# Third key/value page buffer for the sample attention, with the first pass's low-index promotion moved later

A Trainium2 kernel in raw Bass, reviewed for correctness before it was run.

## The reference

~~~python
import math
import jax, jax.numpy as jnp
from jax import lax
import numpy as np
D_MODEL = 1024
BATCH = 1
SEQ = 1024
DEPTH = 1
DEC_BATCH = 8
DEC_SEQ = 4
PAST_LEN = 256
PAGE_SIZE = 128
N_META = 16
ATT_WIDTH = D_MODEL // 2
POOL_WIDTH = D_MODEL - ATT_WIDTH
N_ATT_HEADS = 4
HEAD_DIM = ATT_WIDTH // N_ATT_HEADS
QK_DIM = HEAD_DIM // 2
ROPE_DIM = QK_DIM // 4
ROPE_THETA = 500000.0
POOL_WINDOWS = (2, 4, 8, 16)
N_POOL_GROUPS = len(POOL_WINDOWS)
POOL_GROUP_DIM = POOL_WIDTH // N_POOL_GROUPS
POOL_STATE = max(POOL_WINDOWS) - 1
IN_WIDTH = 3 * ATT_WIDTH + POOL_WIDTH
N_KEYS = 128
N_EXPERTS = N_KEYS * N_KEYS
PEER_HEADS = 8
PEER_QDIM = 256
PEER_HALF = PEER_QDIM // 2
PEER_TOPK = 16
PEER_BLOCK = 128
Q_BLOCK = 128
EPS = 1e-6
NEG = -1e30
kernel_name = 'hymba_diffattn_pool_peer_step'
def rmsnorm(x, g):
    xf = x.astype(jnp.float32)
    y = xf * lax.rsqrt(jnp.mean(xf * xf, axis=-1, keepdims=True) + EPS)
    return (y * g.astype(jnp.float32)).astype(x.dtype)
def rope(x, pos):
    inv = ROPE_THETA ** (-jnp.arange(0, ROPE_DIM, 2, dtype=jnp.float32) / ROPE_DIM)
    ang = pos.astype(jnp.float32)[:, None] * inv[None, :]
    cos = jnp.cos(ang)[:, None, None, :]
    sin = jnp.sin(ang)[:, None, None, :]
    xr = x[..., :ROPE_DIM].astype(jnp.float32)
    x1, x2 = xr[..., :ROPE_DIM // 2], xr[..., ROPE_DIM // 2:]
    rot = jnp.concatenate([x1 * cos - x2 * sin, x2 * cos + x1 * sin], axis=-1)
    return jnp.concatenate([rot.astype(x.dtype), x[..., ROPE_DIM:]], axis=-1)
def diff_attn(q, k, v, q_pos, k_pos, lam):
    s = jnp.einsum('bqhcd,bkhcd->bchqk', q, k).astype(jnp.float32) * (QK_DIM ** -0.5)
    mask = k_pos[None, :] <= q_pos[:, None]
    s = jnp.where(mask, s, NEG)
    p = jax.nn.softmax(s, axis=-1)
    a = p[:, 0] - lam * p[:, 1]
    return jnp.einsum('bhqk,bkhd->bqhd', a.astype(v.dtype), v)
def attn_blocks(q, k, v, pos, lam):
    B, T = q.shape[0], q.shape[1]
    nb = -(-T // Q_BLOCK)
    tp = nb * Q_BLOCK
    qp = jnp.pad(q, ((0, 0), (0, tp - T), (0, 0), (0, 0), (0, 0)))
    qpos = jnp.arange(tp)
    def blk(i):
        st = i * Q_BLOCK
        qb = lax.dynamic_slice_in_dim(qp, st, Q_BLOCK, axis=1)
        pb = lax.dynamic_slice_in_dim(qpos, st, Q_BLOCK)
        return diff_attn(qb, k, v, pb, pos, lam)
    o = lax.map(blk, jnp.arange(nb))
    o = jnp.moveaxis(o, 0, 1).reshape(B, tp, N_ATT_HEADS, HEAD_DIM)
    return o[:, :T]
def pool_mix(p, prev, pos, w_pool, b_pool, pool_scale):
    B, T, _ = p.shape
    ext = jnp.concatenate([prev.astype(p.dtype), p], axis=1)
    cz = jnp.pad(jnp.cumsum(ext.astype(jnp.float32), axis=1), ((0, 0), (1, 0), (0, 0)))
    means = []
    for g, w in enumerate(POOL_WINDOWS):
        c0, c1 = g * POOL_GROUP_DIM, (g + 1) * POOL_GROUP_DIM
        tot = cz[:, POOL_STATE + 1:POOL_STATE + 1 + T, c0:c1] - cz[:, POOL_STATE + 1 - w:POOL_STATE + 1 - w + T, c0:c1]
        cnt = jnp.minimum(pos + 1, w).astype(jnp.float32)[None, :, None]
        means.append(tot / cnt)
    d = (jnp.concatenate(means, axis=-1) - p.astype(jnp.float32)).astype(p.dtype)
    d = d.reshape(B, T, N_POOL_GROUPS, POOL_GROUP_DIM)
    y = jnp.einsum('btgc,gcd->btgd', d, w_pool) + b_pool
    y = y.reshape(B, T, POOL_WIDTH) * pool_scale
    return y, ext[:, -POOL_STATE:]
def peer(x, w_query, sub_keys, w_u, w_v):
    B, T, D = x.shape
    n = B * T
    nb = -(-n // PEER_BLOCK)
    xf = jnp.pad(x.reshape(n, D), ((0, nb * PEER_BLOCK - n), (0, 0))).reshape(nb, PEER_BLOCK, D)
    def blk(xb):
        q = (xb @ w_query).reshape(PEER_BLOCK, PEER_HEADS, 2, PEER_HALF)
        s = jnp.einsum('thcd,hcnd->thcn', q, sub_keys).astype(jnp.float32)
        sv, si = lax.top_k(s, PEER_TOPK)
        cand = (sv[:, :, 0, :, None] + sv[:, :, 1, None, :]).reshape(PEER_BLOCK, PEER_HEADS, PEER_TOPK * PEER_TOPK)
        cidx = (si[:, :, 0, :, None] * N_KEYS + si[:, :, 1, None, :]).reshape(PEER_BLOCK, PEER_HEADS, PEER_TOPK * PEER_TOPK)
        top, sel = lax.top_k(cand, PEER_TOPK)
        eidx = jnp.take_along_axis(cidx, sel, axis=-1)
        gate = jax.nn.softmax(top, axis=-1)
        a = jnp.einsum('td,thkd->thk', xb, w_u[eidx])
        a = jax.nn.gelu(a.astype(jnp.float32), approximate=False) * gate
        return jnp.einsum('thk,thkd->td', a.astype(xb.dtype), w_v[eidx])
    y = lax.map(blk, xf).reshape(nb * PEER_BLOCK, D)[:n]
    return y.reshape(B, T, D)
def hybrid_layer(x, pos, pool_prev, past_k, past_v, lam, lam_init, norm1_g, w_in, q_norm_g, k_norm_g,
                 subln_g, w_pool, b_pool, pool_scale, w_out, norm2_g, w_query, sub_keys, w_u, w_v):
    B, T, _ = x.shape
    h = rmsnorm(x, norm1_g)
    z = h @ w_in
    q, k, v, p = jnp.split(z, [ATT_WIDTH, 2 * ATT_WIDTH, 3 * ATT_WIDTH], axis=-1)
    q = rope(rmsnorm(q.reshape(B, T, N_ATT_HEADS, 2, QK_DIM), q_norm_g), pos)
    k = rope(rmsnorm(k.reshape(B, T, N_ATT_HEADS, 2, QK_DIM), k_norm_g), pos)
    v = v.reshape(B, T, N_ATT_HEADS, HEAD_DIM)
    if past_k is None:
        att = attn_blocks(q, k, v, pos, lam)
    else:
        n_past = past_k.shape[1]
        k_all = jnp.concatenate([past_k.astype(k.dtype), k], axis=1)
        v_all = jnp.concatenate([past_v.astype(v.dtype), v], axis=1)
        att = diff_attn(q, k_all, v_all, pos, jnp.arange(n_past + T), lam)
    att = rmsnorm(att, subln_g) * (1.0 - lam_init)
    pool_y, pool_new = pool_mix(p, pool_prev, pos, w_pool, b_pool, pool_scale)
    x = x + jnp.concatenate([att.reshape(B, T, ATT_WIDTH), pool_y], axis=-1) @ w_out
    x = x + peer(rmsnorm(x, norm2_g), w_query, sub_keys, w_u, w_v)
    return x, k.reshape(B, T, N_ATT_HEADS, 2 * QK_DIM), v, pool_new
def setup_inputs(seed: int = 0) -> dict:
    key = jax.random.key(seed)
    ks = jax.random.split(key, 26)
    f32 = jnp.float32
    n_pages = PAST_LEN // PAGE_SIZE
    n_pool = (DEC_BATCH * n_pages * 5) // 4
    nrm = lambda k, s, sc: jax.random.normal(k, s, f32) * sc
    gain = lambda k, s: 1.0 + 0.05 * jax.random.normal(k, s, f32)
    perm = jax.random.permutation(ks[5], n_pool)[:DEC_BATCH * n_pages]
    return {
        'x_prompt': nrm(ks[0], (BATCH, SEQ, D_MODEL), 1.0),
        'x_sample': nrm(ks[1], (DEC_BATCH, DEC_SEQ, D_MODEL), 1.0),
        'cache_k': nrm(ks[2], (DEPTH, n_pool, PAGE_SIZE, N_ATT_HEADS, 2 * QK_DIM), 1.0),
        'cache_v': nrm(ks[3], (DEPTH, n_pool, PAGE_SIZE, N_ATT_HEADS, HEAD_DIM), 1.0),
        'state_pool': nrm(ks[4], (DEPTH, DEC_BATCH, POOL_STATE, POOL_WIDTH), 1.0),
        'page_table': perm.reshape(DEC_BATCH, n_pages).astype(jnp.int32),
        'meta_tokens': nrm(ks[6], (N_META, D_MODEL), 1.0),
        'norm1_g': gain(ks[7], (DEPTH, D_MODEL)),
        'w_in': nrm(ks[8], (DEPTH, D_MODEL, IN_WIDTH), D_MODEL ** -0.5),
        'q_norm_g': gain(ks[9], (DEPTH, QK_DIM)),
        'k_norm_g': gain(ks[10], (DEPTH, QK_DIM)),
        'lambda_q1': nrm(ks[11], (DEPTH, QK_DIM), 0.1),
        'lambda_k1': nrm(ks[12], (DEPTH, QK_DIM), 0.1),
        'lambda_q2': nrm(ks[13], (DEPTH, QK_DIM), 0.1),
        'lambda_k2': nrm(ks[14], (DEPTH, QK_DIM), 0.1),
        'subln_g': gain(ks[15], (DEPTH, HEAD_DIM)),
        'w_pool': nrm(ks[16], (DEPTH, N_POOL_GROUPS, POOL_GROUP_DIM, POOL_GROUP_DIM), POOL_GROUP_DIM ** -0.5),
        'b_pool': nrm(ks[17], (DEPTH, N_POOL_GROUPS, POOL_GROUP_DIM), 0.02),
        'pool_scale': gain(ks[18], (DEPTH, POOL_WIDTH)),
        'w_out': nrm(ks[19], (DEPTH, D_MODEL, D_MODEL), D_MODEL ** -0.5),
        'norm2_g': gain(ks[20], (DEPTH, D_MODEL)),
        'w_query': nrm(ks[21], (DEPTH, D_MODEL, PEER_HEADS * PEER_QDIM), D_MODEL ** -0.5),
        'sub_keys': nrm(ks[22], (DEPTH, PEER_HEADS, 2, N_KEYS, PEER_HALF), PEER_HALF ** -0.5),
        'w_u': nrm(ks[23], (DEPTH, N_EXPERTS, D_MODEL), D_MODEL ** -0.5),
        'w_v': nrm(ks[24], (DEPTH, N_EXPERTS, D_MODEL), 0.3),
    }
def reference(x_prompt, x_sample, cache_k, cache_v, state_pool, page_table, meta_tokens, norm1_g, w_in,
              q_norm_g, k_norm_g, lambda_q1, lambda_k1, lambda_q2, lambda_k2, subln_g, w_pool, b_pool,
              pool_scale, w_out, norm2_g, w_query, sub_keys, w_u, w_v):
    B = x_prompt.shape[0]
    DB, S = x_sample.shape[0], x_sample.shape[1]
    n_past = page_table.shape[1] * PAGE_SIZE
    xp = jnp.concatenate([jnp.broadcast_to(meta_tokens[None].astype(x_prompt.dtype), (B, N_META, D_MODEL)), x_prompt], axis=1)
    xs = x_sample
    pos_p = jnp.arange(xp.shape[1])
    pos_s = n_past + jnp.arange(S)
    pk, pv, pp, sk, sv, sp = [], [], [], [], [], []
    for l in range(DEPTH):
        lam_init = 0.8 - 0.6 * math.exp(-0.3 * l)
        lam = (jnp.exp(jnp.sum(lambda_q1[l].astype(jnp.float32) * lambda_k1[l].astype(jnp.float32)))
               - jnp.exp(jnp.sum(lambda_q2[l].astype(jnp.float32) * lambda_k2[l].astype(jnp.float32))) + lam_init)
        w = (norm1_g[l], w_in[l], q_norm_g[l], k_norm_g[l], subln_g[l], w_pool[l], b_pool[l], pool_scale[l],
             w_out[l], norm2_g[l], w_query[l], sub_keys[l], w_u[l], w_v[l])
        zero_prev = jnp.zeros((B, POOL_STATE, POOL_WIDTH), xp.dtype)
        xp, k_new, v_new, pool_new = hybrid_layer(xp, pos_p, zero_prev, None, None, lam, lam_init, *w)
        pk.append(k_new); pv.append(v_new); pp.append(pool_new)
        past_k = cache_k[l][page_table].reshape(DB, n_past, N_ATT_HEADS, 2, QK_DIM)
        past_v = cache_v[l][page_table].reshape(DB, n_past, N_ATT_HEADS, HEAD_DIM)
        xs, k_new, v_new, pool_new = hybrid_layer(xs, pos_s, state_pool[l], past_k, past_v, lam, lam_init, *w)
        sk.append(k_new); sv.append(v_new); sp.append(pool_new)
    y_prompt = xp[:, N_META:]
    y_sample = xs
    return (y_prompt, y_sample, jnp.stack(pk, 0), jnp.stack(pv, 0), jnp.stack(pp, 0),
            jnp.stack(sk, 0), jnp.stack(sv, 0), jnp.stack(sp, 0))
_drawn_inputs = setup_inputs
def setup_inputs(seed=0):
    import zlib
    import numpy as np
    out = dict(_drawn_inputs(seed))
    spreads = {}
    factors = {'b_pool': 3.407}
    for name, (base, spread) in spreads.items():
        noise = np.random.default_rng([zlib.crc32(name.encode()), seed]).standard_normal(out[name].shape)
        drawn = base * np.exp(spread * noise) if base else spread * noise
        out[name] = __import__('jax').numpy.asarray(drawn.astype(out[name].dtype))
    for name, factor in factors.items():
        out[name] = (out[name] * factor).astype(out[name].dtype)
    return out
~~~

## The kernel before

This version passed the check below.

Parts that the change does not touch are left out, as marked.

~~~python
import math
from contextlib import ExitStack
import concourse.bass as bass
from concourse import mybir
import numpy as np
F32 = mybir.dt.float32
BF16 = mybir.dt.bfloat16
I32 = mybir.dt.int32
U32 = mybir.dt.uint32
ALU = mybir.AluOpType
ACT = mybir.ActivationFunctionType
AX = mybir.AxisListType
P = 128
D = 1024
DC = D // P
ATT = 512
HEADS = 4
QK = 64
ROPE = QK // 4
HALF = ROPE // 2
INW = 3 * ATT + 512
META = 16
SEQ = 1024
SEQS = 8
NEW = 4
PAST = 256
PAGE = 128
PAGES = PAST // PAGE
TILES = 9
LAST = TILES - 1
TAIL = META + SEQ - LAST * P
ROWS8 = TAIL + SEQS * NEW
KEYS = LAST * P
KTW = KEYS + ROWS8
WINDOWS = (2, 4, 8, 16)
STATE = 15
PH = 8
NK = 128
TOPK = 16
GROUPS = 2 * PH
PICKS = PH * TOPK
NEXP = NK * NK
EPS = 1e-6
NEG = -1e30
LAM_INIT = 0.8 - 0.6 * math.exp(-0.3 * 0)
SLOTS = 5
GRP = 4
SW = PAST + ROWS8
FOLD = 64
ROWSF = FOLD + ROWS8
TOPU = 10
_SHORT = -PICKS % SLOTS
_LONG = (PICKS - _SHORT * (SLOTS - 1)) // SLOTS
SLOT = [s for i in range(_LONG + _SHORT) for s in range(SLOTS - 1 if 10 <= i < 10 + _SHORT else SLOTS)]
USE = [SLOT[:k + 1].count(SLOT[k]) for k in range(PICKS)]
EARLY = 1
class Plan:
    head0, headw = 1, 9
    scores, scale, exp = (0, 1, 2, 3), (3, 4), (5, 5)
    combine, flip, evac, values = (7, 8), (9, 10, 11), (10, 11, 11), (11, 12, 13, 14)
    att = head0 + HEADS * headw + 6
    squares, norm, flip_att = att + 1, att + 3, att + 4
    project = flip_att + 1
    x1 = project + 2 * DC
    flip_x1 = (x1 + 1, x1 + 2)
    r2 = x1 + 2
    route = x1 + 3
    take = (route + DC, route + 2 * DC, route + 3 * DC, route + 4 * DC)
    top = take[0] + 1
    gate = top + 4 * TOPU
    sample0, samplew = take[0], 20
    sample_out = sample0 + samplew * SEQS // GRP
    promote = PICKS - 10
    residual, x1n_free = 16, 24
    @classmethod
    def head(cls, k, at, h):
        return [i for i, a in enumerate(at) if k == cls.head0 + cls.headw * h + a]
class Counter:
    def __init__(self, eng):
        self.eng, self.count = eng, {}
    def __call__(self, sem, more=1):
        self.count[sem] = self.count.get(sem, 0) + more
# ... lines 83 to 87 left out
def build(nc, x, xT, g1T, w_in, gqk, cs, mt, mst, state, w_pool, b_poolT, scaleT, wqT, skT, g2T, g2b, lams,
          rows01, w_out, subT, mask, mext, msam, ktc, vc, pages, wuv, iota,
          y_all, k_all, v_all, p_last, state_old):
    with ExitStack() as ctx:
        def sb(name, n, dt=F32):
            return ctx.enter_context(nc.sbuf_tensor(name, [P, n], dt))
        def pb(name, n):
            return ctx.enter_context(nc.psum_tensor(name, [P, n], F32))
        def sem(name):
            return ctx.enter_context(nc.semaphore(name))
        sam_dram = nc.dram_tensor("sam_dram", [P, ATT], F32).ap()
        qp_dram = nc.dram_tensor("qp_dram", [TILES, P, 1024], F32).ap()
        big1 = sb("big1", 16384)
        big2 = sb("big2", 16384)
        KT = sb("KT", HEADS * KTW)
        V = sb("V", TILES * ATT)
# ... lines 104 to 122 left out
        sm = sb("sm", P)
        pt = sb("pt", SEQS * PAGES, I32)
        w_in_sb = big1[:, :].rearrange("p (q c n) -> p q c n", q=4, c=DC)
        wqT_sb = big1[:, :].rearrange("p (j n) -> p j n", j=GROUPS)
        w_out_sb = big1[:, 0:8192].rearrange("p (c n) -> p c n", c=DC)
        ring = [big1[:, 8192 + 2048 * i:8192 + 2048 * (i + 1)] for i in range(4)] + [slot5[:, :]]
        att = maskw
        w_route = big2[:, :].rearrange("p (c n) -> p c n", c=DC)
        KT3 = KT[:, :].rearrange("p (h n) -> p h n", h=HEADS)
        V3 = V[:, :].rearrange("p (t n) -> p t n", t=TILES)
        def part(lo, n):
            return big2[:, lo:lo + n]
        hxT = [part(0, 1024), part(1024, 1024)]
        hx = [part(2048, 1024), part(3072, 1024)]
# ... lines 137 to 143 left out
        hcs = [part(13824, ROPE), part(13840, ROPE)]
        hwp = part(13856, 512)
        hst = part(14368, 512)
        hmst = part(14880, 512)
        hrope = part(15392, 512)
        hg1 = part(15904, DC)
        e0, e1, aT, x1n = (work[:, a:a + 1024] for a in (0, 1024, 2048, 3072))
        scores = work[:, 0:2048].rearrange("p (g n) -> p g n", g=GROUPS)
        cand = work[:, 0:2048].rearrange("p (h n) -> p h n", h=PH)
        onehot = work[:, 0:2048].rearrange("p (h k j) -> p h k j", h=PH, k=TOPK)
        skT_sb = work[:, 0:2048].rearrange("p (j n) -> p j n", j=GROUPS)
        qT = qpw[:, 0:512].rearrange("p (h n) -> p h n", h=HEADS)
        pyT = qpw[:, 512:1024].rearrange("p (g n) -> p g n", g=HEADS)
        sv = qpw[:, 0:256].rearrange("p (g k) -> p g k", g=GROUPS)
        si = qpw[:, 256:512].bitcast(U32).rearrange("p (g k) -> p g k", g=GROUPS)
        sif = qpw[:, 512:768].rearrange("p (g k) -> p g k", g=GROUPS)
        tv = qpw[:, 768:896].rearrange("p (h k) -> p h k", h=PH)
        tpos = qpw[:, 896:1024].bitcast(U32).rearrange("p (h k) -> p h k", h=PH)
        mask_sb = maskw[:, :].bitcast(BF16)
        posa, posb, pick1, pick2 = (maskw[:, a:a + PICKS] for a in (0, 128, 256, 384))
        ex0, ex1, exT = ext[:, 0:ROWS8], ext[:, ROWS8:2 * ROWS8], ext[:, 2 * ROWS8:]
        QZ = diag[:, 0:P * (1 + HEADS)]
        AZ = ring[4][:, 0:P * (1 + 3 * HEADS)]
        PT = ring[4][:, P * (1 + 3 * HEADS):2 * D].rearrange("p (k n) -> p k n", k=3)
        Ps = h2c[:, 0:SW]
        msam_sb = [h2c[:, SW * g:SW * (g + 1)] for g in (1, 2)]
        sam_kv = [ring[3][:, 0:PAGES * 512], ring[3][:, PAGES * 512:]]
        sam_q = ring[2][:, 0:512].rearrange("p (h n) -> p h n", h=HEADS)
        sam_o = aT[:, 0:ATT]
        add_o = e1[:, ATT:2 * ATT]
        def col(i, n=1):
            return sm[:, i:i + n]
        ss1, rs1, ss16, rs16 = col(0), col(1), col(4, 16), col(20, 16)
        eps = col(36)
        coef = col(38, 4)
        nmx = col(42, 4)
        sums = col(46, 4)
        rc = col(50, 2)
        ss4, rs4 = col(52, 4), col(56, 4)
        ss2, rs2, r2 = col(60), col(61), col(62)
        gsum, grec = col(64, 8), col(72, 8)
        snm, ssum, src, scoef = col(80), col(81), col(82), col(83)
        lamt = col(84, 4)
        bpT, scT, g2c, subc, r01 = col(88, 4), col(92, 4), col(96, 8), col(104), col(106, 3)
        nm = col(110, 2)
        Y = pb("Y", 1024)
        S0 = pb("S0", 1024)
        S1 = pb("S1", 1024)
        T = pb("T", 512)
        O = pb("O", 512)
        S = [S0, S1]
        zbank = [Y[:, 0:512], Y[:, 512:1024], S0[:, 0:512], S0[:, 512:1024]]
        qTp, kTp = S1[:, 0:512], S1[:, 512:1024]
        dTp, pyp = T[:, :], O[:, :]
        sam_s, sam_y = Y[:, 0:SW], Y[:, 512:1024]
        route_bank = [S0[:, 0:512], S0[:, 512:1024], S1[:, 0:512], S1[:, 512:1024]]
        pe_own, act_own, dve_own, pool_own = sem("pe_own"), sem("act_own"), sem("dve_own"), sem("pool_own")
# ... lines 201 to 235 left out
        fold_ready, fold_free = sem("fold_ready"), sem("fold_free")
        folded = sem("folded")
        route_w = sem("route_w")
        wo_in, wo_ready = sem("wo_in"), sem("wo_ready")
        lam_ready, lam_done = sem("lam_ready"), sem("lam_done")
        a_over = sem("a_over")
        x1n_free = sem("x1n_free")
        mask_in = sem("mask_in")
        qp_in = sem("qp_in")
        x1_in = sem("x1_in")
        s_free = sem("s_free")
        s_ready = sem("s_ready")
        nm_ready, exp_ready = sem("nm_ready"), sem("exp_ready")
        a_ready, a_used = sem("a_ready"), sem("a_used")
        t_free, t_ready = sem("t_free"), sem("t_ready")
        t_evac = sem("t_evac")
        o_ready, o_free = sem("o_ready"), sem("o_free")
        att_raw = sem("att_raw")
        ss4_ready, rs4_ready = sem("ss4_ready"), sem("rs4_ready")
        att_ready = sem("att_ready")
        proj_ready = sem("proj_ready")
        x1_ready, x1_sq = sem("x1_ready"), sem("x1_sq")
        rs2_ready, r2_ready = sem("rs2_ready"), sem("r2_ready")
        route_ready, sc_ready = sem("route_ready"), sem("sc_ready")
        gexp_in, gexp_out = sem("gexp_in"), sem("gexp_out")
        kv_free = sem("kv_free")
        kv_in = [sem("kv_in0"), sem("kv_in1")]
        sam_in = sem("sam_in")
        sam_min, sam_exp, sam_a = sem("sam_min"), sem("sam_exp"), sem("sam_a")
        sam_store = sem("sam_store")
        add_free, add_in = sem("add_free"), sem("add_in")
        qz_ready, qz_free = sem("qz_ready"), sem("qz_free")
        pt_ready = sem("pt_ready")
        idx_lo, idx_hi = sem("idx_lo"), sem("idx_hi")
        slot_free = [sem(f"slot_free{s}") for s in range(SLOTS)]
        landed = [sem(f"landed{s}") for s in range(SLOTS)]
        dot_ready = sem("dot_ready")
        diag_ready = sem("diag_ready")
        y_ready = sem("y_ready")
        y_free = sem("y_free")
        y_store = sem("y_store")
        y_stored = sem("y_stored")
        x1n_read = sem("x1n_read")
        gate_ready = sem("gate_ready")
        block = ctx.enter_context(nc.Block())
        def tile_rows(t):
            return P if not isinstance(t, int) or t < LAST else ROWS8
        @block.sync
        def _(sp):
            n = Counter(sp)
            def head_load(t, par):
                sp.wait_ge(in_free, n(in_free))
                sp.dma_start(hxT[par], xT[t]).then_inc(xT_in[par], 16)
# ... lines 289 to 330 left out
                head_load(2 * j + 2, 0)
                head_store(2 * j + 1, 1)
                n.settle()
            for q in range(4):
                sp.wait_ge(w_in_free, n(w_in_free))
                sp.dma_start(wqT_sb[:, 4 * q:4 * q + 4, :], wqT[4 * q:4 * q + 4].rearrange("j p n -> p j n"))\
                    .then_inc(wq_in[q], 16)
            head_store(LAST, 0)
            sp.sem_inc(head_over, 1)
            def a_load(t):
                sp.wait_ge(a_over, n(a_over))
                sp.dma_start(mask_sb, mask[t]).then_inc(mask_in, 16)
                sp.dma_start(qpw[:, :], qp_dram[t]).then_inc(qp_in, 16)
            def x_load(t):
                sp.wait_ge(x1n_free, n(x1n_free))
                sp.dma_start(x1n, x[t]).then_inc(x1_in, 16)
            def sample_load():
                for g in range(SEQS // GRP):
                    sp.dma_start(msam_sb[g], msam[g]).then_inc(sam_in, 16)
                sp.dma_start(sam_q.rearrange("p h n -> p (h n)"), qp_dram[LAST][:, 0:512]).then_inc(sam_in, 16)
                for i in range(2 * SEQS):
                    g, what, b = i // (2 * GRP), (ktc, vc)[i // GRP % 2], i % GRP
                    sp.wait_ge(kv_free, n(kv_free))
                    for j in range(PAGES):
                        at = (GRP * g + b) * PAGES + j
                        page = sp.value_load(pt[0:1, at:at + 1], min_val=0, max_val=ktc.shape[0] - 1)
                        sp.dma_start(sam_kv[i % 2][:, j * 512:(j + 1) * 512], what[page]).then_inc(kv_in[i % 2], 16)
                sp.wait_ge(sam_store, n(sam_store))
                sp.dma_start(sam_dram, sam_o).then_inc(stored, 16)
                sp.wait_ge(stored, n(stored, 16))
                sp.sem_inc(y_stored, 1)
            def y_out(t):
                r = tile_rows(t)
                sp.wait_ge(y_store, n(y_store))
                sp.dma_start(y_all[t][0:r, :], (aT if r == P else e0)[0:r, :]).then_inc(stored, 16)
                sp.wait_ge(stored, n(stored, 16))
                sp.sem_inc(y_stored, 1)
            a_load(0)
            x_load(0)
            sp.wait_ge(folded, n(folded))
            sp.dma_start(w_out_sb, w_out.rearrange("(c p) n -> p c n", p=P)).then_inc(wo_in, 16)
            sp.wait_ge(folded, n(folded))
            sample_load()
            a_load(1)
            n.settle()
            with sp.Fori(0, LAST - 1) as t:
                x_load(t + 1)
                a_load(t + 2)
                y_out(t)
                n.settle()
            x_load(LAST)
            sp.wait_ge(add_free, n(add_free))
            sp.dma_start(add_o, sam_dram).then_inc(add_in, 16)
# ... lines 384 to 386 left out
        def _(pool):
# ... lines 388 to 417 left out
            def gather(r, steps):
                for k in range(steps):
# ... lines 420 to 423 left out
                    pool.wait_ge(slot_free[SLOT[k]], n(slot_free[SLOT[k]]))
                    pool.indirect_dma_start(ring[SLOT[k]][0:r, :], None, wuv,
                                            bass.IndirectOffsetOnAxis(ap=idx_c[0:r, k:k + 1], axis=0)
                                            ).then_inc(landed[SLOT[k]], 16)
# ... lines 428 to 432 left out
        def _(pe):
# ... lines 434 to 534 left out
                    return
                if m == 0:
                    pe.wait_ge(a_ready, n(a_ready))
                pe.wait_ge(t_free, n(t_free))
                for i in range(1 if first else 4):
                    b = 4 * m + i
                    mm = pe.transpose(T[:, i * P:(i + 1) * P], e0[:, b * P:(b + 1) * P], ident[:, :])
                mm.then_inc(t_ready, 1)
            def values(h, u, last, first):
                if u == 0:
                    pe.wait_ge(t_evac, n(t_evac, 3 if last else 1 if first else 2))
                    pe.sem_inc(a_used, 1)
                    if h == 0:
                        pe.wait_ge(o_free, n(o_free))
                for b in (2 * u, 2 * u + 1):
                    if first and b > 0:
                        continue
                    mm = pe.matmul(O[:, h * P:(h + 1) * P], aT[:, b * P:(b + 1) * P], V3[:, b, h * P:(h + 1) * P],
                                   start=(b == 0), stop=first or b == LAST - 1 and not last, skip_group_check=True)
                if u == 3 and last:
                    mm = pe.matmul(O[:, h * P:(h + 1) * P], exT[0:ROWS8, :], V3[0:ROWS8, LAST, h * P:(h + 1) * P],
                                   start=False, stop=True, skip_group_check=True)
                if u == (0 if first else 3) and h == HEADS - 1:
                    mm.then_inc(o_ready, 1)
            def sample_scores(b):
                bl = b % GRP
                pe.wait_ge(qz_ready, n(qz_ready))
                pe.wait_ge(kv_in[b % 2], n(kv_in[b % 2], 32))
                for h in range(HEADS):
                    lo = P + P * h - (bl * 32 + h * 8)
                    w = QZ[:, lo:lo + P]
                    a, z = (bl == 0 and h == 0), (bl == GRP - 1 and h == HEADS - 1)
                    for i in range(PAGES):
                        pe.matmul(sam_s[:, i * P:(i + 1) * P], w, sam_kv[b % 2][:, (i * HEADS + h) * P:(i * HEADS + h + 1) * P],
                                  start=a and i == 0, stop=z, skip_group_check=True)
                    mm = pe.matmul(sam_s[:, PAST:SW], w, KT3[:, h, KEYS:KTW], start=False, stop=z,
                                   skip_group_check=True)
                mm.then_inc(qz_free, 1)
            def sample_flip():
                pe.wait_ge(sam_a, n(sam_a))
                pe.wait_ge(t_free, n(t_free))
                pe.transpose(T[:, 0:P], Ps[:, 0:P], ident[:, :])
                pe.transpose(T[:, P:2 * P], Ps[:, P:2 * P], ident[:, :])
                pe.transpose(T[0:ROWS8, 2 * P:3 * P], Ps[:, 2 * P:SW], ident[:, :]).then_inc(t_ready, 1)
            def sample_values(b):
                pe.wait_ge(qz_ready, n(qz_ready))
                pe.wait_ge(kv_in[b % 2], n(kv_in[b % 2], 32))
                for h in range(HEADS):
                    z = b == SEQS - 1
                    for i in range(PAGES + 1):
                        lo = P + P * (HEADS * i + h) - (TAIL + NEW * b)
                        if i < PAGES:
                            w, v = AZ[:, lo:lo + P], sam_kv[b % 2][:, i * 512 + h * P:i * 512 + (h + 1) * P]
                        else:
                            w, v = AZ[0:ROWS8, lo:lo + P], V3[0:ROWS8, LAST, h * P:(h + 1) * P]
                        mm = pe.matmul(sam_y[:, h * P:(h + 1) * P], w, v, start=(b == 0 and h == 0 and i == 0),
                                       stop=z and i == PAGES, skip_group_check=True)
                mm.then_inc(qz_free, 1)
            def flip_att():
                pe.wait_ge(att_ready, n(att_ready))
                pe.wait_ge(t_free, n(t_free))
                for h in range(HEADS):
                    mm = pe.transpose(T[:, h * P:(h + 1) * P], att[:, h * P:(h + 1) * P], ident[:, :])
                mm.then_inc(t_ready, 1)
            def project(u):
                c, m = divmod(u, 2)
                if u == 0:
                    pe.wait_ge(t_evac, n(t_evac))
                    pe.wait_ge(s_free, n(s_free))
                lhs = aT[:, c * P:(c + 1) * P] if c < HEADS else pyT[:, c - HEADS, :]
                mm = pe.matmul(S0[:, m * 512:(m + 1) * 512], lhs, w_out_sb[:, c, m * 512:(m + 1) * 512],
                               start=(c == 0), stop=(c == DC - 1), skip_group_check=True)
                if u == 2 * DC - 1:
                    mm.then_inc(proj_ready, 1)
            def flip_x1(m):
                if m == 0:
                    pe.wait_ge(x1_ready, n(x1_ready))
                pe.wait_ge(t_free, n(t_free))
                for i in range(4):
# ... lines 614 to 625 left out
            def a_part(k, last=False, first=False):
                at = Plan
                for h in range(HEADS):
                    for u in at.head(k, at.scores, h):
# ... lines 630 to 634 left out
                if first:
                    for g in range(SEQS // GRP):
                        s = at.sample0 + at.samplew * g
                        for i in range(GRP):
                            if k == s + 2 * i + 1:
                                sample_scores(GRP * g + i)
                            if k == s + 12 + 2 * i + 1:
                                sample_values(GRP * g + i)
                        if k == s + 10:
                            sample_flip()
# ... lines 645 to 653 left out
            def g_step(k, r, steps):
# ... lines 655 to 659 left out
                for m in range(2):
                    mm = pe.matmul(Y[0:w, m * 512:(m + 1) * 512], diag[0:r, s * P:s * P + w],
                                   ring[s][0:r, D + m * 512:D + (m + 1) * 512],
                                   start=(k == 0), stop=(k == steps - 1), skip_group_check=True)
                mm.then_inc(slot_free[s] if k < steps - 1 else y_ready, 1)
                if k == Plan.residual:
                    for m in range(2):
                        mm = pe.matmul(Y[0:w, m * 512:(m + 1) * 512], ident[:, 0:w], x1n[:, m * 512:(m + 1) * 512],
# ... lines 668 to 683 left out
        def _(act):
# ... lines 685 to 748 left out
            def a_part(k, last=False, first=False):
                at = Plan
                for h in range(HEADS):
                    for c in at.head(k, at.exp, h):
# ... lines 753 to 763 left out
                if first:
                    for g in range(SEQS // GRP):
                        s = at.sample0 + at.samplew * g
                        if k == s + 9:
# ... lines 768 to 796 left out
                for q in range(4):
                    if k == at.take[q]:
# ... lines 799 to 805 left out
                        if q == 3:
                            act.sem_inc(s_free, 1)
                if k == at.gate + 1:
                    act.wait_ge(gexp_in, n(gexp_in))
                    act.activation(gate_n[:, :], gate_n[:, :], ACT.Exp).then_inc(gexp_out, 1)
# ... lines 811 to 827 left out
                act.activation(diag[0:r, s * P:s * P + w], (ident if r == P else fold_id)[0:r, 0:w], ACT.Copy,
                               scale=amp[0:r, s:s + 1]).then_inc(diag_ready, 1)
            for k in range(PICKS):
                a_part(k, first=True)
            n.settle()
            with act.Fori(0, LAST - 1):
                for k in range(PICKS):
                    g_step(k, P)
                    a_part(k)
                n.settle()
            for k in range(PICKS):
                g_step(k, P)
                a_part(k, last=True)
            for k in range(PICKS // 2):
                g_step(k, ROWSF)
        @block.vector
        def _(dve):
            n = Counter(dve)
            dve.memset(eps, EPS).then_inc(dve_own, 1)
            dve.wait_ge(dve_own, n(dve_own))
            dve.sem_inc(eps_ready, 1)
            dve.sem_inc(in_free, 2)
            dve.sem_inc(qk_free, 2)
            dve.sem_inc(kTp_free, 1)
            dve.sem_inc(py_free, 1)
            dve.sem_inc(s_free, 1)
            dve.sem_inc(kv_free, 2)
            dve.sem_inc(y_stored, 1)
            dve.sem_inc(slot_free[0], 1)
            dve.sem_inc(slot_free[1], 1)
            dve.sem_inc(x1n_free, 1)
            dve.wait_ge(c_dve, n(c_dve, 10 * 16))
            for i in range(2):
                dve.tensor_tensor_reduce(out=att[:, i * 128:i * 128 + QK], in0=att[:, i * 128:i * 128 + QK],
                                         in1=att[:, i * 128 + QK:(i + 1) * 128], scale=1.0, scalar=0.0,
                                         op0=ALU.mult, op1=ALU.add, accum_out=lamt[:, i:i + 1]).then_inc(dve_own, 1)
                dve.wait_ge(dve_own, n(dve_own))
            dve.sem_inc(lam_ready, 1)
            dve.sem_inc(a_over, 1)
            n.settle()
            def head(par, t):
                dve.wait_ge(sq_ready, n(sq_ready))
                dve.reciprocal(rs1, rs1).then_inc(r1_ready, 1)
                dve.wait_ge(qk_raw, n(qk_raw))
                qk = hqk[par]
                qk3 = qk.rearrange("p (g n) -> p g n", g=16)
                dve.tensor_tensor(hsq, qk, qk, ALU.mult).then_inc(dve_own, 1)
                dve.wait_ge(dve_own, n(dve_own))
                dve.tensor_reduce(ss16, hsq.rearrange("p (g n) -> p g n", g=16), AX.X, ALU.add).then_inc(ss16_ready, 1)
                dve.wait_ge(rs16_ready, n(rs16_ready))
                dve.reciprocal(rs16, rs16).then_inc(dve_own, 1)
                dve.wait_ge(dve_own, n(dve_own))
                dve.tensor_tensor(qk3, qk3, rs16.unsqueeze(2).to_broadcast([P, 16, QK]), ALU.mult)\
# ... lines 881 to 991 left out
            def sample(k, g, s):
                for i in range(GRP):
                    b = GRP * g + i
                    if k == s + 2 * i:
                        if b == 0:
                            dve.wait_ge(sam_in, n(sam_in, 16 * (SEQS // GRP + 1)))
                            dve.memset(QZ, 0.0).then_inc(dve_own, 1)
                            dve.memset(AZ, 0.0).then_inc(dve_own, 1)
                            dve.wait_ge(dve_own, n(dve_own, 2))
                        if i > 0:
                            dve.wait_ge(qz_free, n(qz_free))
                            dve.sem_inc(kv_free, 1)
                        for c in range(2):
                            r = slice(QK * c, QK * c + QK)
# ... lines 1006 to 1009 left out
                if k == s + 8:
                    dve.wait_ge(qz_free, n(qz_free))
                    dve.sem_inc(kv_free, 1)
                    dve.tensor_tensor_reduce(out=Ps, in0=sam_s, in1=msam_sb[g], scale=-(QK ** -0.5), scalar=3e38,
                                             op0=ALU.add, op1=ALU.min, accum_out=snm).then_inc(dve_own, 1)
                    dve.wait_ge(dve_own, n(dve_own))
                    dve.sem_inc(sam_min, 1)
                if k == s + 10:
# ... lines 1018 to 1022 left out
                    dve.tensor_scalar(Ps, Ps, src, None, ALU.mult).then_inc(sam_a, 1)
                for i in range(GRP):
                    b = GRP * g + i
                    if k == s + 12 + 2 * i:
                        if i == 0:
                            dve.wait_ge(pt_ready, n(pt_ready))
                        else:
                            dve.wait_ge(qz_free, n(qz_free))
                            dve.sem_inc(kv_free, 1)
                        for kind in range(PAGES + 1):
                            r = slice(0, P if kind < PAGES else ROWS8)
                            src4 = PT[r, kind, i * 32:(i + 1) * 32].rearrange("p (h n) -> p h n", h=HEADS)
                            to = AZ[r, P + P * HEADS * kind:P + P * HEADS * (kind + 1)]\
                                .rearrange("p (h n) -> p h n", h=HEADS)[:, :, 0:NEW]
                            dve.tensor_tensor(to, src4[:, :, 0:NEW], src4[:, :, NEW:2 * NEW], ALU.add)\
                                .then_inc(dve_own, 1)
                        dve.wait_ge(dve_own, n(dve_own, PAGES + 1))
                        dve.sem_inc(qz_ready, 1)
                if k == s + 19:
                    dve.wait_ge(qz_free, n(qz_free))
                    dve.sem_inc(kv_free, 1)
            def sample_out():
                dve.tensor_copy(sam_o, sam_y).then_inc(dve_own, 1)
# ... lines 1046 to 1048 left out
                for s in range(2, SLOTS):
                    dve.sem_inc(slot_free[s], 1)
            def top16(values, indices, source, which, lo):
                m = len(which)
                for g in which:
                    dve.max(values[:, g, lo:lo + 8], source[:, g, :]).then_inc(dve_own, 1)
                dve.wait_ge(dve_own, n(dve_own, m))
                for g in which:
                    dve.max_index(indices[:, g, lo:lo + 8], values[:, g, lo:lo + 8], source[:, g, :])\
                        .then_inc(dve_own, 1)
                dve.wait_ge(dve_own, n(dve_own, m))
                if lo == 0:
                    for g in which:
                        dve.match_replace(source[:, g, :], values[:, g, lo:lo + 8], source[:, g, :], -3e38)\
                            .then_inc(dve_own, 1)
                    dve.wait_ge(dve_own, n(dve_own, m))
            def lookup(pick, pos, half, q):
# ... lines 1066 to 1071 left out
                dve.wait_ge(dve_own, n(dve_own))
                keys = sif.rearrange("p (h c) k -> p h c k", c=2)[:, hs, half, :]
                dve.tensor_tensor(onehot[:, hs], onehot[:, hs], keys.unsqueeze(2).to_broadcast(shape), ALU.mult)\
                    .then_inc(dve_own, 1)
                dve.wait_ge(dve_own, n(dve_own))
# ... lines 1077 to 1115 left out
            def a_part(k, last=False, first=False):
                at = Plan
                for h in range(HEADS):
                    for c in at.head(k, at.scale, h):
# ... lines 1120 to 1124 left out
                if first:
                    for g in range(SEQS // GRP):
                        sample(k, g, at.sample0 + at.samplew * g)
                    if k == at.sample_out:
# ... lines 1129 to 1155 left out
                if k == at.r2:
# ... lines 1157 to 1159 left out
                    dve.sem_inc(r2_ready, 1)
                if at.top <= k < at.top + 4 * TOPU:
                    top_part(*divmod(k - at.top, TOPU))
                g3 = gate_n[:, :].rearrange("p (h k) -> p h k", h=PH)
                if k == at.gate:
                    dve.tensor_tensor(g3, tv, tv[:, :, 0:1].to_broadcast([P, PH, TOPK]), ALU.subtract)\
                        .then_inc(dve_own, 1)
                    dve.wait_ge(dve_own, n(dve_own))
                    dve.sem_inc(gexp_in, 1)
                if k == at.gate + 2:
                    dve.wait_ge(gexp_out, n(gexp_out))
                    dve.tensor_reduce(gsum, g3, AX.X, ALU.add).then_inc(dve_own, 1)
# ... lines 1172 to 1197 left out
            def g_step(t, k, r):
                s = SLOT[k]
                dve.wait_ge(landed[s], t * (16 * SLOT.count(s)) + 16 * USE[k])
                dot = dve.tensor_tensor_reduce(out=ring[s][0:r, 0:D], in0=ring[s][0:r, 0:D], in1=h2c[0:r, :],
                                               scale=1.0, scalar=0.0, op0=ALU.mult, op1=ALU.add,
                                               accum_out=dots[0:r, s:s + 1])
# ... lines 1204 to 1206 left out
                    dot.then_inc(dve_own, 1)
                    dve.wait_ge(dve_own, n(dve_own))
                    dve.sem_inc(dot_ready, 1)
            def finish(r, last_slot):
                dve.wait_ge(y_ready, n(y_ready))
                dve.sem_inc(slot_free[last_slot], 1)
                dve.tensor_copy((aT if r == P else e0)[0:r, :], Y[0:r, :]).then_inc(dve_own, 1)
                dve.wait_ge(dve_own, n(dve_own))
                dve.sem_inc(y_free, 1)
                dve.sem_inc(y_store, 1)
            def g_rest(t, last):
                for k in range(EARLY, PICKS):
                    g_step(t, k, P)
                    if k == Plan.x1n_free:
                        dve.wait_ge(x1n_read, n(x1n_read))
                        dve.sem_inc(x1n_free, 1)
                    a_part(k, last)
                    if k == Plan.promote:
                        promote_lo(last)
            def turn(t, last):
                promote(last)
                for k in range(EARLY):
                    g_step(t, k, ROWSF if last else P)
                finish(P, SLOT[PICKS - 1])
            for k in range(PICKS):
                a_part(k, first=True)
                if k == Plan.top + 2 * TOPU:
                    promote_lo()
            promote()
            for k in range(EARLY):
                g_step(0, k, P)
            n.settle()
            with dve.Fori(0, LAST - 1) as t:
                g_rest(t, False)
                turn(t + 1, False)
                n.settle()
            g_rest(LAST - 1, True)
            turn(LAST, True)
            for k in range(EARLY, PICKS // 2):
                g_step(LAST, k, ROWSF)
            finish(ROWS8, SLOT[PICKS // 2 - 1])
def rotary_table():
    pos = np.zeros(TILES * P)
    pos[:META + SEQ] = np.arange(META + SEQ)
    pos[META + SEQ:LAST * P + ROWS8] = PAST + np.arange(SEQS * NEW) % NEW
    inv = (np.float32(500000.0) ** (-np.arange(0, ROPE, 2, dtype=np.float32) / ROPE)).astype(np.float32)
    ang = (pos.astype(np.float32)[:, None] * inv[None, :]).astype(np.float64)
    return np.concatenate([np.cos(ang), np.sin(ang)], 1).astype(np.float32).reshape(TILES, P, ROPE)
def pool_tables():
    cur = np.zeros((TILES, P, 2, 4, P), np.float32)
    old = np.zeros((SEQS, STATE, 4, P), np.float32)
    for g, w in enumerate(WINDOWS):
        for t in range(TILES):
# ... lines 1260 to 1274 left out
def masks(bf16):
# ... lines 1276 to 1280 left out
    for p in range(TAIL):
        extra[p, :p + 1] = 0
    sample = np.full((SEQS // GRP, P, SW), NEG, np.float32)
    sample[:, :, :PAST] = 0
    for g in range(SEQS // GRP):
        for r in range(P):
            b, s = GRP * g + r // 32, r % NEW
            lo = PAST + TAIL + NEW * b
            sample[g, r, lo:lo + s + 1] = 0
    return full.astype(bf16), extra, sample
def kernel(x_prompt, x_sample, cache_k, cache_v, state_pool, page_table, meta_tokens, norm1_g, w_in,
# ... lines 1292 to 1316 left out
    ins = dict(
# ... lines 1318 to 1321 left out
        gqk=np.concatenate([wide(np.tile(a["q_norm_g"], 8)), wide(np.tile(a["k_norm_g"], 8))], 1),
# ... lines 1323 to 1342 left out
    for name, v in ins.items():
        arrays["in_" + name] = v = np.ascontiguousarray(v)
        args.append(nc.dram_tensor("in_" + name, v.shape, mybir.dt.from_np(v.dtype), kind="ExternalInput").ap())
    for name, shape in outs.items():
        args.append(nc.dram_tensor("out_" + name, shape, F32, kind="ExternalOutput").ap())
# ... lines 1348 to 1358 left out
~~~

## The change

The decode-sequence attention streams sixteen key or value loads through staging buffers carved from gather slots that are still idle in the first pass. The change deepens that staging from two buffers to three, using the unused upper half of `ring[2]`, so that SP can run one load further ahead of TensorE. The buffer index now follows the global load order: four key loads and then four value loads per group. The first pass also hands the low half of the expert indices to the gather queue at `Plan.gate` instead of `Plan.top + 2 * TOPU`, so the page loads do not compete with early gathers.

~~~diff
--- before.py
+++ after.py
@@ -52,8 +52,9 @@
 _SHORT = -PICKS % SLOTS
 _LONG = (PICKS - _SHORT * (SLOTS - 1)) // SLOTS
 SLOT = [s for i in range(_LONG + _SHORT) for s in range(SLOTS - 1 if 10 <= i < 10 + _SHORT else SLOTS)]
 USE = [SLOT[:k + 1].count(SLOT[k]) for k in range(PICKS)]
+KVBUF = 3
 EARLY = 1
 class Plan:
     head0, headw = 1, 9
     scores, scale, exp = (0, 1, 2, 3), (3, 4), (5, 5)
@@ -166,9 +167,9 @@
         AZ = ring[4][:, 0:P * (1 + 3 * HEADS)]
         PT = ring[4][:, P * (1 + 3 * HEADS):2 * D].rearrange("p (k n) -> p k n", k=3)
         Ps = h2c[:, 0:SW]
         msam_sb = [h2c[:, SW * g:SW * (g + 1)] for g in (1, 2)]
-        sam_kv = [ring[3][:, 0:PAGES * 512], ring[3][:, PAGES * 512:]]
+        sam_kv = [ring[3][:, 0:PAGES * 512], ring[3][:, PAGES * 512:], ring[2][:, PAGES * 512:]]
         sam_q = ring[2][:, 0:512].rearrange("p (h n) -> p h n", h=HEADS)
         sam_o = aT[:, 0:ATT]
         add_o = e1[:, ATT:2 * ATT]
         def col(i, n=1):
@@ -258,9 +259,9 @@
         rs2_ready, r2_ready = sem("rs2_ready"), sem("r2_ready")
         route_ready, sc_ready = sem("route_ready"), sem("sc_ready")
         gexp_in, gexp_out = sem("gexp_in"), sem("gexp_out")
         kv_free = sem("kv_free")
-        kv_in = [sem("kv_in0"), sem("kv_in1")]
+        kv_in = [sem(f"kv_in{i}") for i in range(KVBUF)]
         sam_in = sem("sam_in")
         sam_min, sam_exp, sam_a = sem("sam_min"), sem("sam_exp"), sem("sam_a")
         sam_store = sem("sam_store")
         add_free, add_in = sem("add_free"), sem("add_in")
@@ -353,9 +354,10 @@
                     sp.wait_ge(kv_free, n(kv_free))
                     for j in range(PAGES):
                         at = (GRP * g + b) * PAGES + j
                         page = sp.value_load(pt[0:1, at:at + 1], min_val=0, max_val=ktc.shape[0] - 1)
-                        sp.dma_start(sam_kv[i % 2][:, j * 512:(j + 1) * 512], what[page]).then_inc(kv_in[i % 2], 16)
+                        sp.dma_start(sam_kv[i % KVBUF][:, j * 512:(j + 1) * 512], what[page])\
+                            .then_inc(kv_in[i % KVBUF], 16)
                 sp.wait_ge(sam_store, n(sam_store))
                 sp.dma_start(sam_dram, sam_o).then_inc(stored, 16)
                 sp.wait_ge(stored, n(stored, 16))
                 sp.sem_inc(y_stored, 1)
@@ -557,16 +559,18 @@
                 if u == (0 if first else 3) and h == HEADS - 1:
                     mm.then_inc(o_ready, 1)
             def sample_scores(b):
                 bl = b % GRP
+                i = (b // GRP * 2 * GRP + bl) % KVBUF
+                keys = sam_kv[i]
                 pe.wait_ge(qz_ready, n(qz_ready))
-                pe.wait_ge(kv_in[b % 2], n(kv_in[b % 2], 32))
+                pe.wait_ge(kv_in[i], n(kv_in[i], 32))
                 for h in range(HEADS):
                     lo = P + P * h - (bl * 32 + h * 8)
                     w = QZ[:, lo:lo + P]
                     a, z = (bl == 0 and h == 0), (bl == GRP - 1 and h == HEADS - 1)
                     for i in range(PAGES):
-                        pe.matmul(sam_s[:, i * P:(i + 1) * P], w, sam_kv[b % 2][:, (i * HEADS + h) * P:(i * HEADS + h + 1) * P],
+                        pe.matmul(sam_s[:, i * P:(i + 1) * P], w, keys[:, (i * HEADS + h) * P:(i * HEADS + h + 1) * P],
                                   start=a and i == 0, stop=z, skip_group_check=True)
                     mm = pe.matmul(sam_s[:, PAST:SW], w, KT3[:, h, KEYS:KTW], start=False, stop=z,
                                    skip_group_check=True)
                 mm.then_inc(qz_free, 1)
@@ -576,16 +580,18 @@
                 pe.transpose(T[:, 0:P], Ps[:, 0:P], ident[:, :])
                 pe.transpose(T[:, P:2 * P], Ps[:, P:2 * P], ident[:, :])
                 pe.transpose(T[0:ROWS8, 2 * P:3 * P], Ps[:, 2 * P:SW], ident[:, :]).then_inc(t_ready, 1)
             def sample_values(b):
+                i = (b // GRP * 2 * GRP + GRP + b % GRP) % KVBUF
+                vals = sam_kv[i]
                 pe.wait_ge(qz_ready, n(qz_ready))
-                pe.wait_ge(kv_in[b % 2], n(kv_in[b % 2], 32))
+                pe.wait_ge(kv_in[i], n(kv_in[i], 32))
                 for h in range(HEADS):
                     z = b == SEQS - 1
                     for i in range(PAGES + 1):
                         lo = P + P * (HEADS * i + h) - (TAIL + NEW * b)
                         if i < PAGES:
-                            w, v = AZ[:, lo:lo + P], sam_kv[b % 2][:, i * 512 + h * P:i * 512 + (h + 1) * P]
+                            w, v = AZ[:, lo:lo + P], vals[:, i * 512 + h * P:i * 512 + (h + 1) * P]
                         else:
                             w, v = AZ[0:ROWS8, lo:lo + P], V3[0:ROWS8, LAST, h * P:(h + 1) * P]
                         mm = pe.matmul(sam_y[:, h * P:(h + 1) * P], w, v, start=(b == 0 and h == 0 and i == 0),
                                        stop=z and i == PAGES, skip_group_check=True)
@@ -850,9 +856,9 @@
             dve.sem_inc(qk_free, 2)
             dve.sem_inc(kTp_free, 1)
             dve.sem_inc(py_free, 1)
             dve.sem_inc(s_free, 1)
-            dve.sem_inc(kv_free, 2)
+            dve.sem_inc(kv_free, KVBUF)
             dve.sem_inc(y_stored, 1)
             dve.sem_inc(slot_free[0], 1)
             dve.sem_inc(slot_free[1], 1)
             dve.sem_inc(x1n_free, 1)
@@ -1229,9 +1235,9 @@
                     g_step(t, k, ROWSF if last else P)
                 finish(P, SLOT[PICKS - 1])
             for k in range(PICKS):
                 a_part(k, first=True)
-                if k == Plan.top + 2 * TOPU:
+                if k == Plan.gate:
                     promote_lo()
             promote()
             for k in range(EARLY):
                 g_step(0, k, P)
~~~

## The check

The check is the build for the chip, then a run in the instruction-level simulator with its race detector on. The run must end, and the outputs must be finite and agree with the reference within bounds. The ways it can end:

A. it passes
B. a data race: two accesses to the same memory (SBUF, PSUM or DRAM) that nothing orders, a PSUM bank conflict among them
C. a semaphore race: a wait that different increments can meet, or an increment or clear that is not ordered with a wait and can change what the wait sees
D. deadlock or hang: instructions wait on each other for ever, whether the build finds the cycle, the simulator stops, or the run times out
E. NaN or inf turns up in an output or on the way
F. wrong values: finite, but they differ from the reference by more than the check allows
G. a read of memory that was never written or still holds another tile's data, or an access out of bounds
H. the build refuses the kernel: no space, an operand or instruction that the hardware rules do not allow, or a check of the builder such as low-precision accumulation
I. the chip stops the program with an error

## The review, before the run

**Buffer index.** SP's load `i` decodes as g = i // 8, kind = i // 4 % 2 and b = i % 4, and it lands in `sam_kv[i % KVBUF]`. `sample_scores` uses `(b // GRP * 2 * GRP + bl) % KVBUF`, which is 8g + bl. `sample_values` uses 8g + 4 + b % 4. Both match SP's `i`, and PE consumes 0..15 in that order. The inner `for i in range(PAGES)` rebinds `i`, but `keys`/`vals` and the `kv_in[i]` wait are taken before it. Safe.

**`kv_in` counts.** Each load is two DMAs of 16, and PE waits with `n(kv_in[i], 32)`. Buffer 0 takes loads 0, 3, 6, 9, 12 and 15, so its waits run from 32 to 192. Buffers 1 and 2 take five loads each, up to 160. A later load cannot help meet an earlier wait, because it is issued only after the buffer's previous reader has finished.

**`kv_free` counts.** DVE starts with `sem_inc(kv_free, KVBUF)`, which gives 3. Each group adds three during scores, one at s+8, three during values and one at s+19. That is 8 per group, 16 in all and 19 in total.

SP's wait for load L is for L+1. It therefore needs L−2 frees, meaning readers 0..L−3 are done, and reader L−3 is the last user of that buffer. Every free follows `dve.wait_ge(qz_free, ...)`, which the reader's last matmul increments, and PE completes matmuls in order. The three leftover counts are harmless (there were two before). The final `sam_store` wait orders the late increments before SP goes on to settle.

**Third buffer's memory.** `ring[2]` is `big1[12288:14336]`, so the new buffer is columns 13312:14336. `sam_q` occupies only 12288:12800, `sam_kv[0..1]` are in `ring[3]`, `w_out_sb` ends at 8192, and AZ and PT are in `ring[4]`. There is no overlap.

- Before use: these columns held `wqT_sb` group j=13. SP passes the second `folded` wait before `sample_load`. The old version already overwrote groups 12, 14 and 15 behind that same wait.
- After use: the gather into slot 2 waits on `slot_free[2]`. Its first credit comes from `for s in range(2, SLOTS)` in `sample_out` at k=115. The last reader of buffer 2 is load 14 (values, b=6), and DVE waits for it at k=95+18=113. Ordered.

**QZ and AZ reuse.** The waits on `qz_free` and the increments of `qz_ready` are unchanged.

**`promote_lo` move.** The Plan gives top=76, gate=116 and sample_out=115, so the call moves from k=96 to k=116. All top parts end at 115. The steady loop calls the same function after `a_part` at k=118, beyond the new position, so the low indices outlive k=116 there. The sample code adds writes to `h2c`, `diag`, ring slots and `sam_o`. Any index tile in those would already have collided with steady-state traffic.

**Deadlock.** Earlier, Pool could issue only gathers 0 and 1 before blocking on slot 2 until k=115. Nothing that DVE needed between 96 and 115 could therefore sit behind those gathers. At gate, DVE's exchange is with ACT (`gexp_in`, `gexp_out`). The first `landed` wait comes after `promote()`, so the indices are released in time. SP's loads depend only on DVE frees, as before.

**Build.** There is one more semaphore. No SBUF or PSUM is added. The slice has the same 1024 fp32 columns as the other two buffers.

**PSUM and numerics.** `sam_s` and `sam_y` keep their banks and start flags. The matmul order is unchanged, so the sums are the same.

**Least trusted place.** The early life of `ring[2][:, 1024:]` deserves the least trust, because the folding loop and the body of `promote_lo` are not shown. The neighbouring columns that passed behind the same wait, and the steady-state call at k=118, close both doubts reasonably.

Chances: A 92%, B 3%, C 1%, D 1%, E 0.5%, F 1%, G 0.5%, H 0.5%, I 0.5%.

Forecast: A.

## The result

The version passed the check.

## Which parts matter

Each of these was run through the same check:

- the change without its part at lines 170 to 262 (from `sam_kv = [ring[3][:, 0:PAGES * 512], ring[3][:, PAGES * 512:]]`) of the kernel before: was refused by the build ("IndexError: list index out of range /   line 1354, in kernel: build(nc, *args) /   line 284, in build: @block.sync")
- the change without its part at lines 580 to 587 (from `pe.wait_ge(qz_ready, n(qz_ready))`) of the kernel before: failed with a data race ("RaceCondition: Single-core race (core 0) / WRITE(big1) without proper synchronization with prior op READ(big1) which is PE instruction #731, but this WRITE is only synchronized with PE instructions through #728. The current op is SDMA packets on HWDGE queue of SP (qSPDynamicHW) engines 0,1,2,3,4,5,6,7,8,9,10,11,12,13,14,15 (#114 on engine 0). / Prior Instruction I-2285 :  PE Matmult wait:S[kv_in1]>=64 out=[dt.float32@Y_set+512:[[1024, 128], [1, 128]]] in=[dt.float32@big1_set+15360:[[16384, 128], [1, 128]], dt.float32@slot5_set+108:[[2048, 128], [1, 128]]")

## Why

SP, PE and DVE have to agree on three things: which buffer a load uses, how much has landed, and how many buffers are free.

**Which buffer.** SP writes load `i` to `sam_kv[i % KVBUF]`, four key loads and then four value loads per group. `sample_scores` takes `(b // GRP * 2 * GRP + bl) % KVBUF`, and `sample_values` takes `(b // GRP * 2 * GRP + GRP + b % GRP) % KVBUF`. Both formulas give the load number modulo three. With two buffers `b % 2` gave the same parity, because both 4 and 8 are even. With three buffers that shortcut no longer works.

The run that kept the old `sample_values` shows the effect. There SP and the scores used three buffers, while the values used `b % 2`. The reported matmul waits on `kv_in1` for 64 and reads `big1_set+15360`, the start of `sam_kv[1]`. Its other operand is at `slot5_set+108`. With TAIL = 16 and b = 1, `lo` for h = 0 and i = 0 is 128 − 20 = 108, so this is the first matmul of `sample_values(1)`.

Load 4 brings `kv_in1` to 64, so the wait passes, but load 4 belongs to `sample_values(0)`. The next writer of buffer 1 is load 7. It waits for `kv_free` 8, which is the three seeds plus five frees. The fifth free follows `sample_values(0)`, so nothing orders load 7 behind `sample_values(1)`, and the detector reported a race. In the full change `sample_values(1)` reads load 5 in buffer 2, and the same free is the right guard for buffer 1.

**How many buffers.** The list of three slices and three semaphores belongs with `KVBUF`. The run without that part was refused with `IndexError: list index out of range`.

**How many are free.** `dve.sem_inc(kv_free, KVBUF)` seeds three credits. Load L waits for L+1, so readers 0 to L−3 are done, and L−3 is the buffer's previous reader. Each later credit follows `dve.wait_ge(qz_free, n(qz_free))`, which the reader's last matmul increments. By this count a seed of four would let a load overtake that reader, and a seed of two would only let SP run less far ahead. Neither was run.

**How much has landed.** A load is two DMAs of 16 and PE waits for 32 more each time. The buffer's next load is not issued before its reader ends, so no other DMA on that semaphore can fill the count.

**The memory.** The new slice is `big1` columns 13312 to 14336. `sam_q` takes 12288 to 12800, the older buffers start at 14336, and AZ and PT lie in `ring[4]`, so none of these overlaps it. SP's second wait on `folded` comes before `sample_load()`. Slot 2 gets its first gather credit in `sample_out` at k = 115. DVE has waited for the last reader of buffer 2, load 14, at k = 95 + 18 = 113.

**The later promotion.** `promote_lo()` moves from k = 96 to k = 116. The steady loop calls the same function at `Plan.promote`, which is 118. It still precedes `promote()` and the first `g_step`, so DVE waits for no gather before releasing its indices.

**Not settled.** No run isolates the promotion move, the seed, SP's index or the scores' index. The body of `promote_lo` and the folding code are among the lines left out; for those the pass of the whole version is the evidence.

## On a chip

The pass does not show whether the third buffer and the later promotion save any time on a chip; nothing shown measures that. On landing, the Trainium skill's page "DMA: Bandwidth & Descriptors" warns that two DMAs sharing a semaphore can fill a partial count, and the code avoids this by waiting for the full 32 of both page DMAs, with no later load in flight on that semaphore.

## The review in hindsight

The forecast was right. The deciding step was decoding SP's load `i` into group, kind and sequence and comparing it with both PE formulas: "Both match SP's `i`, and PE consumes 0..15 in that order." The run with the old `sample_values` index fails on a read in `sample_values`, where that agreement is broken.

The second deciding step was the credit count, "reader L−3 is the last user of that buffer", which explains why the reported write was ordered only behind an earlier reader.

The review also checked that the inner loop rebinds `i` only after `keys` and `vals` are taken. It named the early life of the new slice and the unseen body of `promote_lo` as the least certain places. No run isolates either, so that reservation stands. No real flaw shows in the reasoning.

## What to carry to other kernels

When a rotating buffer changes depth, derive the producer's running index and every consumer's index from one sequence and compare them load by load; a parity shortcut that works for two buffers can fail for three. Then check that the free-credit seed equals the depth and that one credit is returned per load, in load order, after its reader has finished, so that load L waits for the reader of load L minus the depth. A consumer left on the old index can still have its semaphore wait satisfied, by another load's data, so a wait that passes is no proof that the right load is protected.
